# A change to a kernel

A Trainium2 kernel in Tile. Each change is traced through the code before it is run; then its result is given, and at the end why.

## The inputs

From the reference program:

~~~python
D_MODEL = 1024
BATCH = 1
SEQ = 1024
DEPTH = 2
N_MIXERS = 2
N_LRU_LAYERS = (DEPTH + N_MIXERS - 1) // N_MIXERS
N_RWKV_LAYERS = DEPTH // N_MIXERS
D_RNN = 1280
LRU_BLOCKS = 10
LRU_BLOCK = D_RNN // LRU_BLOCKS
CONV_WIDTH = 4
LRU_C = 8.0
LRU_MIN_RAD = 0.9
LRU_MAX_RAD = 0.999
RW_HEAD = 64
RW_HEADS = D_MODEL // RW_HEAD
LORA_DECAY = 64
LORA_AAA = 64
LORA_MV = 32
LORA_GATE = 160
N_SHIFT_MIX = 6
RW_GN_EPS = 64e-5
D_FF = ((8 * D_MODEL // 3 + 255) // 256) * 256
D_PLE = 256
RMS_EPS = 1e-6
_first_inputs = first_inputs
_narrow_inputs = first_inputs
DEPTH_2 = 1
D_MIX = D_MODEL
D_SSM = D_MIX // 2
D_ATTN = D_MIX // 2
SSM_GROUP_CH = 16
SSM_GROUPS = D_SSM // SSM_GROUP_CH
SSM_STATE = 64
HEAD_DIM = 64
N_HEADS = D_ATTN // HEAD_DIM
KV_HEADS = 2
Q_PER_KV = N_HEADS // KV_HEADS
WINDOW = 128
BLOCK = 128
EPS = 1e-6
SPLIT_SIZES = (D_SSM, D_SSM, N_HEADS * HEAD_DIM, KV_HEADS * HEAD_DIM, KV_HEADS * HEAD_DIM, D_ATTN)
D_IN = sum(SPLIT_SIZES)
def setup_inputs(seed=0):
    out = dict(first_inputs(seed))
    for name, value in second_inputs(seed + 1).items():
        if name != "x":
            out[name + "_2"] = value
    return out
def setup_inputs(seed=0):
    import zlib
    import numpy as np
    out = dict(_drawn_inputs(seed))
    spreads = {}
    factors = {'ssm_b_glu_2': 8.0, 'attn_sinks_2': 3.68, 'pl_b_gate_2': 8.0}
    for name, (base, spread) in spreads.items():
        noise = np.random.default_rng([zlib.crc32(name.encode()), seed]).standard_normal(out[name].shape)
        drawn = base * np.exp(spread * noise) if base else spread * noise
        out[name] = jnp.asarray(drawn.astype(out[name].dtype))
    for name, factor in factors.items():
        out[name] = (out[name] * factor).astype(out[name].dtype)
    return out
~~~

## The kernel

This version passes the check below. Parts that the changes do not touch are left out, as marked.

~~~python
from collections import deque
from contextlib import ExitStack
from itertools import chain, islice
import concourse.bass as bass
import concourse.tile as tile
from concourse import mybir
from concourse.masks import make_identity
F32 = mybir.dt.float32
F32R = mybir.dt.float32r
I32 = mybir.dt.int32
AF = mybir.ActivationFunctionType
ALU = mybir.AluOpType
ADD, SUB, MUL, MAX = ALU.add, ALU.subtract, ALU.mult, ALU.max
# ... lines 14 to 16 left out
HALF = 512
# ... lines 18 to 22 left out
class Weights:
    def __init__(self, nc, ctx, tc, bufs=3, raw=2):
        self.nc = nc
        self.raw = ctx.enter_context(tc.tile_pool(name="wraw", bufs=raw))
        self.split = ctx.enter_context(tc.tile_pool(name="wsplit", bufs=bufs))
        self.nraw = raw
# ... lines 29 to 34 left out
    def _load(self, i):
        key, parts, kp, nk, m = self.jobs[i]
        t = self.raw.tile([128, 1024], F32, tag="wr", name="wr")
# ... lines 38 to 42 left out
    def _split(self, i):
        key, parts, kp, nk, m = self.jobs[i]
        t = self.loaded[i]
        hi = self.split.tile([128, 1024], F32R, tag="whi", name="whi")
        lo = self.split.tile([128, 1024], F32R, tag="wlo", name="wlo")
        s = (slice(0, kp), slice(0, nk * m))
        self.nc.scalar.copy(out=hi[s], in_=t[s])
        if kp < 128:
            s = (slice(64, 96), s[1])
            self.nc.vector.tensor_tensor(out=hi[s], in0=t[s], in1=f32(hi[s]), op=SUB)
        else:
            self.nc.vector.tensor_tensor(out=lo[s], in0=t[s], in1=f32(hi[s]), op=SUB)
# ... lines 55 to 79 left out
class Kernel:
# ... lines 81 to 122 left out
    def load_vecs(self, pool):
# ... lines 124 to 134 left out
        total = sum(n for _, n in chunks)
        self.vecs = self.const.tile([128, total], F32, name="vecs")
        base = 0
        for z, (cur, n) in enumerate(chunks):
# ... lines 139 to 150 left out
    def t512(self, tag, bufs=2, dt=F32, n=HALF, pool=None):
# ... lines 152 to 167 left out
    def split(self, hi, lo, src):
        self.nc.scalar.copy(out=hi, in_=src)
        self.nc.vector.tensor_tensor(out=lo, in0=src, in1=f32(hi), op=SUB)
    def split3(self, out, src, q):
        self.nc.scalar.copy(out=out[0:96, :], in_=src[0:96, :])
        r = slice(32 * q, 32 * q + 32)
        self.nc.vector.tensor_tensor(out=out[r, :], in0=src[r, :], in1=f32(out[r, :]), op=SUB)
# ... lines 175 to 179 left out
    def norm_add(self, s, k, half, h=None):
        self.norm_split(s, k, half, h)
        self.norm_sq(s, k, half)
    def norm_split(self, s, k, half, h=None):
# ... lines 184 to 186 left out
        hi = s["pool"][half].tile([128, HALF], F32R, tag=f"hi{k}_{half}", name="hgh")
        lo = s["pool"][half].tile([128, HALF], F32R, tag=f"lo{k}_{half}", name="hgl")
        nc.scalar.activation(out=hi, in_=h, func=AF.Copy, scale=g)
        nc.vector.scalar_tensor_tensor(out=lo, in0=h, scalar=g, in1=f32(hi), op0=MUL, op1=SUB)
# ... lines 191 to 194 left out
        if half not in s["acc"]:
# ... lines 196 to 203 left out
    def norm_rstd(self, s, half):
# ... lines 205 to 208 left out
        nc.scalar.activation(out=r, in_=p, func=AF.Sqrt, scale=1.0 / D, bias=self.epsc)
# ... lines 210 to 224 left out
    def load_x(self, yp):
# ... lines 226 to 229 left out
        for half in range(2):
            for c in range(2):
                for t in range(4):
                    if t < 3:
                        a = yp.tile([128, HALF], F32, tag=f"y{'hl'[c]}{t}_{half}", name="xt")
# ... lines 235 to 239 left out
            if half == 0:
                self.W.prefetch()
                next(vecs)
        for half in range(2):
            for k in range(KD):
# ... lines 245 to 251 left out
                if half == 0 and k == 0:
                    next(vecs)
# ... lines 254 to 256 left out
        yield from vecs
# ... lines 258 to 272 left out
    def hawk_consts(self, pool):
        nc = self.nc
        tt = nc.vector.tensor_tensor
        v10 = lambda n, o=0: self.vecs[:, self.vcol[n] + o:self.vcol[n] + o + 10]
        self.cb = pool.tile([128, 10], F32, name="convb")
        tt(out=self.cb, in0=v10("lru_conv_w"), in1=v10("lru_conv_w", 10), op=ADD)
        for q in (20, 30):
            tt(out=self.cb, in0=self.cb, in1=v10("lru_conv_w", q), op=ADD)
        tt(out=self.cb, in0=self.cb, in1=v10("lru_b_in", 10), op=MUL)
        tt(out=self.cb, in0=self.cb, in1=v10("lru_conv_b"), op=ADD)
# ... lines 283 to 286 left out
        nc.scalar.activation(out=t[0], in_=t[0], func=AF.Exp, scale=-1.0)
# ... lines 288 to 300 left out
    def hawk(self, yp):
        def ht(tag, bufs=2, dt=F32, n=HALF):
# ... lines 303 to 305 left out
        tt, act = nc.vector.tensor_tensor, nc.scalar.activation
# ... lines 307 to 311 left out
        def rec_product(j, half, w):
# ... lines 313 to 317 left out
            R = ht("hR", 2, n=HALF + 3)
            if half == 0:
                nc.vector.tensor_scalar(out=R[:, 0:3], in0=self.ones[:, 0:3], scalar1=self.v("lru_b_in", 10 + j),
                                        scalar2=-1.0, op0=MUL, op1=MUL)
            else:
                nc.vector.tensor_copy(out=R[:, 0:3], in_=st[j, 0]["R"][:, HALF:HALF + 3])
            tt(out=R[:, 3:], in0=p, in1=n0["rstd"][half], op=MUL)
            st[j, half] = {"R": R}
        def rec_conv(j, half):
            R = st[j, half]["R"]
            X = ht("hX", 2)
            cw = self.vcol["lru_conv_w"]
            nc.vector.tensor_scalar(out=X, in0=R[:, 0:HALF], scalar1=self.vecs[:, cw + j:cw + j + 1],
                                    scalar2=self.cb[:, j:j + 1], op0=MUL, op1=ADD)
            for q in range(1, 4):
                c = cw + 10 * q + j
                nc.vector.scalar_tensor_tensor(out=X, in0=R[:, q:q + HALF], scalar=self.vecs[:, c:c + 1],
                                               in1=X, op0=MUL, op1=ADD)
            xh, xl = ht("hxh", 2, F32R), ht("hxl", 2, F32R)
            self.split(xh, xl, X)
            st[j, half].update(X=X, xs=(xh, xl))
# ... lines 339 to 346 left out
        def bd_weights(j):
            t = ht("wb", 1, n=256)
            for q, n in enumerate(("lru_w_gate_a", "lru_w_gate_x")):
# ... lines 350 to 353 left out
        def bd_gates(j, w):
            for half in range(2):
# ... lines 356 to 363 left out
                nc.gpsimd.tensor_tensor(out=s["i"], in0=s["i"], in1=s["X"], op=MUL)
            for half in range(2):
                s = st[j, half]
                act(out=s["b"], in_=s["r"], func=AF.Tanh, scale=self.hc[:, j:j + 1])
        def bd_decay(j):
            for half in range(2):
                s = st[j, half]
                act(out=s["a"], in_=s["r"], func=AF.Exp, scale=self.hc[:, j:j + 1])
                act(out=s["r"], in_=s["a"], func=AF.Square)
                nc.vector.scalar_tensor_tensor(out=s["b"], in0=s["r"], scalar=1.0, in1=s["b"], op0=ADD, op1=MUL)
            for half in range(2):
                b = st[j, half]["b"]
                act(out=b, in_=b, func=AF.Sqrt, scale=-1.0)
# ... lines 377 to 387 left out
        def bd_split(j, half):
            if j < 9:
                yh, yl = (yp.tile([128, HALF], F32R, tag=f"y{q}{j % 3}_{half}", name="y") for q in "hl")
# ... lines 391 to 411 left out
        def out_last(a):
            wq = [self.W.get(("hout", a, q)) for q in range(2)]
            for half in range(2):
                for m in range(8):
                    w = tuple(t[:, :, (m % 4) * 128:(m % 4 + 1) * 128] for t in wq[m // 4])
                    out_rows(a, m, half, w)
                    self.norm_add(self.n1, m, half)
                    yield
                self.norm_done(self.n1, half)
        x = self.load_x(yp)
        for _ in range(8):
            next(x)
        for j in range(11):
            if j < 10:
                w = self.W.get(("hrec", j))
            if j == 0:
                rec(0, 0, w)
                wg = self.W.get(("hgate", 0))
                yield from x
# ... lines 431 to 455 left out
            if j < 10:
                for a, q in self.HO.get(j, ()):
                    yield from outp(a, q)
            else:
                self.n1 = self.norm_begin(self.hg, lambda k: self.v("norm_ffn", k))
                yield from outp(6, 0)
                yield from outp(6, 1)
# ... lines 463 to 465 left out
        yield from out_last(8)
# ... lines 467 to 480 left out
    def ffn(self, i, nin, nout, mp, blocks):
        nc = self.nc
        tt = nc.vector.tensor_tensor
        for (a, e), halves in blocks:
            mid = {}
            for f in range(a, e):
                g = {}
                for u in range(2):
                    w = self.W.get(("fin", i, f, u, halves))
                    for half in halves:
                        p = self.psum()
                        self.mm3(p, w, self.xof(nin, half), 8)
                        self.run_deferred()
                        t = self.t512(f"f{u}_{half}", 1, pool=mp)
                        tt(out=t, in0=p, in1=nin["rstd"][half], op=MUL)
                        if u == 0:
                            nc.scalar.activation(out=t, in_=t, func=AF.Silu)
                            g[half] = t
                        else:
                            tt(out=t, in0=t, in1=g[half], op=MUL)
                            hi = mp.tile([128, HALF], F32R, tag=f"mh{f - a}_{half}", name="mh")
                            lo = mp.tile([128, HALF], F32R, tag=f"ml{f - a}_{half}", name="ml")
                            self.split(hi, lo, t)
                            mid[f - a, half] = (hi, lo)
                        yield
            last = e == 22
            for m in range(8):
                w = self.W.get(("fout", i, a, m, halves))
                for half in halves:
                    p = self.psum()
                    self.mm3(p, w, lambda k: mid[k, half], e - a)
                    self.run_deferred()
                    self.add_h(m, half, p)
                    if last:
                        self.norm_add(nout, m, half)
                        if m == 7:
                            self.norm_done(nout, half)
                    yield
    def load_p(self, r, src, pool, halves=(0, 1)):
        nc = self.nc
        for half in halves:
# ... lines 522 to 524 left out
            for k in range(2):
# ... lines 526 to 528 left out
                hi = pool.tile([128, HALF], F32R, tag=f"ph{k}_{half}", name="ph")
                lo = pool.tile([128, HALF], F32R, tag=f"pl{k}_{half}", name="pl")
                nc.scalar.copy(out=hi, in_=p)
                nc.vector.tensor_tensor(out=lo, in0=p, in1=f32(hi), op=SUB)
# ... lines 533 to 540 left out
    def ple(self, i, nin, pp, fin, halves, last=None, px=None):
        nc = self.nc
        tt = nc.vector.tensor_tensor
        ld = None
        if px is None:
            px = {}
            ld = self.load_p(px, self.i["p"][i, 0], pp, halves)
            next(ld)
        for m in range(8):
# ... lines 550 to 563 left out
            if m == 0 and ld is not None:
                for _ in ld:
# ... lines 566 to 577 left out
    RC = 0.6065306597126334
# ... lines 579 to 594 left out
    def rw_consts(self, pool):
# ... lines 596 to 618 left out
        self.dec = pool.tile([128, 2, 8, 8], F32, name="dec")
# ... lines 620 to 632 left out
        wk, wr, wv = r(i["rw_w_rkv"][0, 1]), r(i["rw_w_rkv"][0, 0]), r(i["rw_w_rkv"][0, 2])
# ... lines 634 to 646 left out
    def rw_shift(self, half, ap):
# ... lines 648 to 653 left out
        for k in range(8):
# ... lines 655 to 664 left out
            nc.gpsimd.tensor_tensor(out=d, in0=x[:, 0:HALF], in1=x[:, 1:], op=SUB)
# ... lines 666 to 680 left out
    def rw_proj(self, half, ap):
# ... lines 682 to 684 left out
        def at(tag, bufs=2, dt=F32, n=HALF):
# ... lines 686 to 690 left out
        for j in range(8):
# ... lines 692 to 694 left out
            nc.scalar.copy(out=t, in_=p)
            act(out=sq, in_=t, func=AF.Square, scale=self.v("rw_k_k", j))
# ... lines 697 to 705 left out
        def lora(name, c, r, f):
# ... lines 707 to 710 left out
            if f is None:
                nc.scalar.copy(out=lo[r, :], in_=p[0:64, :])
# ... lines 713 to 717 left out
        for j in range(8):
# ... lines 719 to 721 left out
            nc.scalar.copy(out=t, in_=p)
# ... lines 723 to 728 left out
        for f in range(4):
            w = [self.W.get(("rv", half, f, 0)), self.W.get(("rv", half, f, 1))]
            for q in range(4):
# ... lines 732 to 740 left out
                nc.scalar.copy(out=vt, in_=p[:, 0:256])
                nc.sync.dma_start(out=self.vD[half * 4 + q, :, f * 256:(f + 1) * 256], in_=vt)
                yield
        x = mix(5)
        for q, m in ((0, 128), (1, 32)):
            w = self.W.get(("rg1", half, q))
            p = self.psum()
            self.mm3(p[0:m, :], w, lambda k: x[k], 8, m=m)
            t = at("kt")
            act(out=t[0:m, :], in_=p[0:m, :], func=AF.Sigmoid)
            nc.sync.dma_start(out=self.sgD[q * 128:q * 128 + m, hs], in_=t[0:m, :])
            yield
    def rw_elem(self, half, ap):
        nc = self.nc
        tt, ts, stt, act = (nc.vector.tensor_tensor, nc.vector.tensor_scalar,
                            nc.vector.scalar_tensor_tensor, nc.scalar.activation)
        gtt = nc.gpsimd.tensor_tensor
        hs = slice(half * HALF, (half + 1) * HALF)
        def at(tag, bufs=2, dt=F32, n=HALF):
            return self.t512(tag, bufs, dt, n, ap)
        halves = (slice(0, 64), slice(64, 128))
        X, W2 = (at("xw", 1, F32R), at("xa", 1, F32R)), (at("w2", 1, F32R, 1024), at("a2", 1, F32R, 1024))
        wl = at("w2l", 1, F32R, 1024)
        raw = [ap.tile([128, 32, 32], F32, tag=t, name=t).rearrange("p a b -> p (a b)") for t in ("lnN", "lnT")]
        x = [at("t_s", 1), at("t_k", 1)]
        for e, n in ((0, "rw_w2"), (1, "rw_a2")):
            for r in halves:
                nc.sync.dma_start(out=x[e][r, :], in_=self.loD[halves[e], hs])
            for r in halves:
                nc.sync.dma_start(out=raw[e][r, :], in_=self.i[n][0])
        for e in range(2):
            nc.scalar.copy(out=X[e], in_=x[e])
            nc.scalar.copy(out=W2[e], in_=raw[e])
            r = halves[1 - e]
            tt(out=X[e][r, :], in0=x[e][r, :], in1=f32(X[e][r, :]), op=SUB)
            r = halves[e]
            tt(out=wl[r, :], in0=raw[e][r, :], in1=f32(W2[e][r, :]), op=SUB)
        yield
        lane = None
        v4 = lambda t: t.rearrange("p (a b c) -> p a b c", b=2, c=64)
        v3 = lambda t: t.rearrange("p (a b) -> p a b", b=128)
        def products(j, AR, KB, rk):
            pb = self.psum("g")
            for q in range(4):
                nc.tensor.matmul(pb[:, 2 * q:2 * q + 2], rk[:, q * 128:(q + 1) * 128], self.hsel[:, 0, 0:2],
                                 start=True, stop=True)
# ... lines 787 to 809 left out
        for j in range(8):
            kr, rr, nb = at("kr", 2), at("rr", 1), at("nb", 1)
            nc.sync.dma_start(out=kr, in_=self.kD[j, :, hs])
            nc.sync.dma_start(out=rr, in_=self.rD[j, :, hs])
            for e in range(2):
                nc.sync.dma_start(out=nb[e * 64:(e + 1) * 64, :],
                                  in_=self.rnD[2 * j + e:2 * j + e + 1, hs].to_broadcast([64, HALF]))
            pw, pa = self.psum("g"), self.psum("g")
            js = slice(j * 128, (j + 1) * 128)
            for e, p in enumerate((pw, pa)):
                nc.tensor.matmul(p, W2[e][:, js], X[e], start=True, stop=False)
            for e, p in enumerate((pw, pa)):
                nc.tensor.matmul(p, wl[halves[e], js], X[e][halves[e], :], start=False, stop=True)
            s, c, kk = at("t_s", 1), at("t_c", 1), at("t_k", 1)
            AR = ap.tile([128, 4, 4, 64], F32, tag="AR", name="AR", bufs=2)
            KB = ap.tile([128, 4, 4, 64], F32, tag="KB", name="KB", bufs=2)
            R, K = AR[:, :, 0:4:3, :], KB[:, :, 0:4:3, :]
            A, B = AR[:, :, 1:3, :], KB[:, :, 1:3, :]
            B3 = B.rearrange("p a b c -> p a (b c)")
            act(out=s, in_=pw, func=AF.Sigmoid, bias=self.v("rw_w0", j))
# ... lines 830 to 843 stand in the diff
            gtt(out=B, in0=B, in1=K, op=MUL)
            gtt(out=K, in0=K, in1=v4(kr), op=MUL)
            rk = at("t_r", 2)
            stt(out=rk, in0=rr, scalar=self.v("rw_r_k", j), in1=kr, op0=MUL, op1=MUL)
            gtt(out=R, in0=R, in1=v4(rr), op=MUL)
            nc.sync.dma_start(out=self.arD[half][j], in_=AR.rearrange("p a b c -> p (a b c)"))
            nc.sync.dma_start(out=self.kbD[half][j], in_=KB.rearrange("p a b c -> p (a b c)"))
            yield
            if late:
                products(*late)
                yield
            late = (j, AR, KB, rk)
            if j == 4:
# ... lines 857 to 871 stand in the diff
        X = ap.tile([128, 32, 32], F32, tag="lnT", name="lnT")
        P = ap.tile([128, 256], F32, tag="lnP", name="lnP", bufs=1)
        src = self.ntD[half].rearrange("je c s t -> (je c) s t")
        for d in range(2):
            nc.sync.dma_start(out=N[d * 64:(d + 1) * 64],
                              in_=src[b * 64:(b + 1) * 64, d * 32:(d + 1) * 32, d * 32:(d + 1) * 32])
        nc.gpsimd.memset(X, 0.0)
        nc.gpsimd.memset(X.rearrange("p t x -> p (t x)")[:, 0:1024:33], 1.0)
        yield
        yield from before
        for s in range(31):
            r, c = 31 - s, s + 1
            p = P[:, 0:r * c].rearrange("p (t x) -> p t x", x=c)
            nc.vector.tensor_tensor(out=p, in0=N[:, s, s + 1:32].unsqueeze(2).to_broadcast([128, r, c]),
                                    in1=X[:, s:s + 1, 0:c].to_broadcast([128, r, c]), op=MUL)
            nc.vector.tensor_tensor(out=X[:, s + 1:32, 0:c], in0=X[:, s + 1:32, 0:c], in1=p, op=ADD)
            yield
        XT = ap.tile([128, 32, 32], F32, tag="lnN", name="lnN")
        nc.vector.tensor_copy(out=XT, in_=X.rearrange("p t x -> p x t"))
        for d in range(2):
            nc.sync.dma_start(out=self.ttD[32 * d:32 * d + 32, b * 64:(b + 1) * 64, 32 * d:32 * d + 32].rearrange("x l t -> l x t"),
                              in_=XT[d * 64:(d + 1) * 64])
        nc.sync.dma_start(out=self.t1D[half][:, b * 64:(b + 1) * 64, :].rearrange("t l x -> l t x"), in_=X[0:64])
        yield
    def rw_b(self, half, bp):
        nc = self.nc
        tt = nc.vector.tensor_tensor
        mm = nc.tensor.matmul
        self.lnw = bp.tile([128, D], F32, name="lnw")
        nc.gpsimd.dma_start(out=self.lnw, in_=self.i["rw_ln_w"].to_broadcast([128, D]))
        st = {}
        def odd(t, e, a=0, n=16):
            return t.rearrange("p (h v) -> p h v", v=64)[:, a + e:a + n:2, :]
        def load(c):
            s = st.setdefault(c, {})
            AR = bp.tile([128, 8, 128], F32, tag="AR", name="AR", bufs=2)
            nc.sync.dma_start(out=AR, in_=self.arD[half][:, :, c * 128:(c + 1) * 128].rearrange("j p x -> p j x"))
            KB, src = bp.tile([128, 8, 128], F32, tag="KB", name="KB", bufs=2), self.kbD[half]
            r = self.hp(c % 2)
            nc.sync.dma_start(out=KB[r], in_=src[:, r, c * 128:(c + 1) * 128].rearrange("j p x -> p j x"))
# ... lines 912 to 932 left out
        def merge(cp):
# ... lines 934 to 942 left out
            X = bp.tile([128, 512], F32, tag="mX", name="mX", bufs=1)
            for sd in range(2):
                r = slice(sd * 64 + 32, sd * 64 + 64)
                nc.scalar.copy(out=X[r, :], in_=p[r, :])
            p = pp[:, 1, :]
            for h in range(16):
                for sd in range(2):
                    r = sd * 64
                    mm(p[r:r + 32, h * 32:h * 32 + 32], X[r + 32:r + 64, h * 32:h * 32 + 32],
                       TT[r + 32:r + 64, h, 32:64], start=True, stop=True)
            for sd in range(2):
                r = slice(sd * 64, sd * 64 + 32)
                nc.scalar.copy(out=TT[r, :, 32:64], in_=p[r, :].rearrange("p (h t) -> p h t", t=32))
# ... lines 956 to 970 left out
        def kbt(c):
# ... lines 972 to 974 left out
            for g in range(2):
# ... lines 976 to 978 left out
                nc.scalar.copy(out=s["KT"][:, g * 512:(g + 1) * 512], in_=p)
# ... lines 980 to 987 left out
        for c in range(8):
# ... lines 989 to 992 left out
            G, AR, KT, ST = s["G"], s["AR"], s["KT"], s["ST"]
# ... lines 994 to 998 left out
            for g in range(2):
# ... lines 1000 to 1009 left out
                for e in range(2):
                    (nc.scalar.copy if e == 0 else nc.vector.tensor_copy)(
# ... lines 1012 to 1014 left out
            for g in range(2):
# ... lines 1016 to 1019 left out
                for e in range(2):
                    (nc.scalar.copy if e == 0 else nc.vector.tensor_copy)(out=odd(ST[ru[e], :], e, 8 * g, 8),
# ... lines 1022 to 1024 left out
            for g in range(2):
# ... lines 1026 to 1032 left out
                tt(out=Sv, in0=Sv, in1=self.dec[:, half, c, 4 * g:4 * g + 4].unsqueeze(2).to_broadcast([128, 4, 64]),
# ... lines 1034 to 1044 left out
            for g in range(2):
# ... lines 1046 to 1049 left out
                for e in range(2):
                    nc.scalar.copy(out=odd(Y[self.hp(c % 2), :], e, 8 * g, 8),
# ... lines 1052 to 1061 left out
        for _ in range(7):
# ... lines 1063 to 1068 left out
    def rw_gn(self, half, cp, Y, V, bp):
        nc = self.nc
        tt = nc.vector.tensor_tensor
# ... lines 1072 to 1076 left out
        nc.vector.tensor_reduce(out=m, in_=h3(Y), axis=mybir.AxisListType.X, op=ADD)
        nc.vector.tensor_scalar(out=m, in0=m, scalar1=1.0 / 64, scalar2=None, op0=MUL)
        tt(out=h3(Y), in0=h3(Y), in1=bc(m), op=SUB)
        nc.scalar.activation(out=q, in_=Y, func=AF.Square)
        nc.vector.tensor_reduce(out=m, in_=h3(q), axis=mybir.AxisListType.X, op=ADD)
        nc.scalar.activation(out=m, in_=m, func=AF.Sqrt, scale=1.0 / 64, bias=self.gneps)
        tt(out=Y, in0=Y, in1=self.lnw, op=MUL)
        nc.vector.reciprocal(out=m, in_=m)
        tt(out=h3(Y), in0=h3(Y), in1=bc(m), op=MUL)
        tt(out=Y, in0=Y, in1=V, op=ADD)
        o = bp.tile([128, 8, 128], F32, tag="gq", name="gq", bufs=1)
        pp = self.psum2()
        for g in range(2):
# ... lines 1090 to 1093 left out
            nc.scalar.copy(out=o[:, 4 * g:4 * g + 4, :], in_=p.rearrange("p (j x) -> p j x", x=128))
# ... lines 1095 to 1124 left out
    def rw_c(self, half, op, nout, qs):
        nc = self.nc
        tt = nc.vector.tensor_tensor
# ... lines 1128 to 1131 left out
        for j in range(8):
            if j % 2 == 0 and len(self.qt) <= j // 2:
                next(qs)
            qt = self.qt[j // 2][:, j % 2, :]
            p = self.psum()
            (wh, wl), (w3, _) = (tuple(t[:, 0, j * 128:(j + 1) * 128] for t in a) for a in w)
            pairs = ((wh, sh), (wh, sl), (wl, sh), (w3[0:96], s3[0:96, :]))
            for n, (a, x) in enumerate(pairs):
                nc.tensor.matmul(p, a, x, start=n == 0, stop=n == 3)
            nc.vector.scalar_tensor_tensor(out=qt, in0=qt, scalar=self.v("rw_ln_b", j), in1=p, op0=ADD, op1=MUL)
            hi, lo = (op.tile([128, HALF], F32R, tag=f"{q}{j}_{half}", name="o") for q in ("hi", "lo"))
# ... lines 1143 to 1166 left out
    def acc_exp(self, out, x, tp, shape):
        ts, tt, stt = self.nc.vector.tensor_scalar, self.nc.vector.tensor_tensor, self.nc.vector.scalar_tensor_tensor
# ... lines 1169 to 1172 left out
        ts(out=n, in0=n, scalar1=magic, scalar2=None, op0=SUB)
# ... lines 1174 to 1178 left out
        tt(out=p, in0=p, in1=r, op=MUL)
        tt(out=p, in0=p, in1=r, op=ADD)
# ... lines 1181 to 1183 left out
        tt(out=out, in0=p, in1=ni.bitcast(F32), op=MUL)
    def acc_sincos(self, so, co, z, tp, shape):
        ts, tt, stt = self.nc.vector.tensor_scalar, self.nc.vector.tensor_tensor, self.nc.vector.scalar_tensor_tensor
# ... lines 1187 to 1189 left out
        ts(out=n, in0=n, scalar1=magic, scalar2=None, op0=SUB)
# ... lines 1191 to 1193 left out
        tt(out=w, in0=r, in1=r, op=MUL)
        ts(out=s, in0=w, scalar1=-1.9515295891e-4, scalar2=8.3321608736e-3, op0=MUL, op1=ADD)
        tt(out=s, in0=s, in1=w, op=MUL)
        stt(out=s, in0=s, scalar=-1.6666654611e-1, in1=w, op0=ADD, op1=MUL)
        tt(out=s, in0=s, in1=r, op=MUL)
        tt(out=s, in0=s, in1=r, op=ADD)
        ts(out=c, in0=w, scalar1=2.443315711809948e-5, scalar2=-1.388731625493765e-3, op0=MUL, op1=ADD)
        tt(out=c, in0=c, in1=w, op=MUL)
        stt(out=c, in0=c, scalar=4.166664568298827e-2, in1=w, op0=ADD, op1=MUL)
        tt(out=c, in0=c, in1=w, op=MUL)
# ... lines 1204 to 1207 left out
        ts(out=m, in0=m, scalar1=magic, scalar2=None, op0=SUB)
# ... lines 1209 to 1211 left out
        tt(out=r, in0=a, in1=b, op=ADD)
        ts(out=w, in0=r, scalar1=-1.0, scalar2=1.0, op0=MUL, op1=ADD)
        ts(out=b, in0=m, scalar1=2.0, scalar2=None, op0=ALU.is_equal)
        tt(out=a, in0=a, in1=b, op=ADD)
# ... lines 1216 to 1223 left out
    def cmul(self, out, a, b, t, eng=None):
# ... lines 1225 to 1227 left out
        e(out=out[0], in0=out[0], in1=t, op=SUB)
# ... lines 1229 to 1231 left out
    def s5_prep(self, tp):
        nc, i = self.nc, self.i
        tt, ts = nc.vector.tensor_tensor, nc.vector.tensor_scalar
# ... lines 1235 to 1250 left out
        for _ in range(8):
            yield
        for t, n in ((lr, "ssm_lam_re_2"), (li, "ssm_lam_im_2")):
            raw = raws[n]
            p = self.aux()
            self.pin(nc.tensor.transpose(p[:, 0:16], raw, self.ident[0:16, 0:16]))
# ... lines 1257 to 1267 left out
        tt(out=zr, in0=lr, in1=step, op=MUL)
        tt(out=zi, in0=li, in1=step, op=MUL)
# ... lines 1270 to 1274 left out
        tt(out=pw[1][0], in0=er, in1=cz, op=MUL)
        tt(out=pw[1][1], in0=er, in1=sz, op=MUL)
# ... lines 1277 to 1283 left out
        tt(out=t0, in0=er, in1=er, op=MUL)
        tt(out=self.rho, in0=t0, in1=t0, op=MUL)
# ... lines 1286 to 1290 left out
        tt(out=den, in0=lr, in1=lr, op=MUL)
        tt(out=t0, in0=li, in1=li, op=MUL)
        tt(out=den, in0=den, in1=t0, op=ADD)
# ... lines 1294 to 1296 left out
        tt(out=f[0], in0=nr, in1=lr, op=MUL)
        tt(out=t0, in0=ni, in1=li, op=MUL)
        tt(out=f[0], in0=f[0], in1=t0, op=ADD)
        tt(out=f[1], in0=ni, in1=lr, op=MUL)
        tt(out=t0, in0=nr, in1=li, op=MUL)
        tt(out=f[1], in0=f[1], in1=t0, op=SUB)
        for q in range(2):
            tt(out=f[q], in0=f[q], in1=den, op=MUL)
        for _ in range(8):
            yield
        for a in range(4):
# ... lines 1308 to 1313 left out
            for t, n in zip(cq, ("ssm_c_re_2", "ssm_c_im_2")):
                src = i[n][0].rearrange("g c n -> (g c) n").rearrange("(t r) n -> t r n", r=128)
                raw = tp.tile([128, 128], F32, tag="craw", name="craw", bufs=1)
                for g in range(2):
                    nc.sync.dma_start(out=raw[:, g * 64:(g + 1) * 64], in_=src[a])
                p = self.aux()
                nc.tensor.transpose(p[:, 0:128], raw, self.ident)
# ... lines 1321 to 1325 left out
            for b in range(2):
                yield from self.s5_pairs(tp, 4 * a + 2 * b, [t[:, 2 * b:2 * b + 2] for t in bq],
                                         [t[:, 2 * b:2 * b + 2] for t in cq], f, pw, npi, blk, nblk, dT)
                yield from self.s5_rot(tp, 4 * a + 2 * b, u)
    def s5_pairs(self, tp, p0, bq, cq, f, pw, npi, blk, nblk, dT):
        nc = self.nc
        tt, ts = nc.vector.tensor_tensor, nc.vector.tensor_scalar
# ... lines 1333 to 1343 left out
        of = lambda X, b: [t[:, :, b] for t in X]
# ... lines 1345 to 1351 left out
        for p in range(2):
# ... lines 1353 to 1356 left out
            nc.scalar.copy(out=M[:, 0:2, :], in_=ps[:, 0:256].rearrange("p (a b) -> p a b", b=128))
            for q in range(2):
                nc.scalar.copy(out=M[:, 2 + q, :], in_=f2(XC[q][:, p, 1:5]))
# ... lines 1360 to 1365 left out
            kk = tp.tile([32, 128], F32, tag="kk", name="kk", bufs=1)
            nc.scalar.copy(out=kk, in_=pk[0:32, 0:128])
            tt(out=kk[:, 0:32], in0=kk[:, 0:32], in1=dg, op=ADD)
            nc.vector.memset(M[:, 4, :], 0.0)
            for q in range(4):
                nc.vector.tensor_copy(out=M[32 * q:32 * q + 32, 4, 32 * q:128], in_=kk[:, 0:128 - 32 * q])
# ... lines 1372 to 1398 left out
        for n, c0, tiles in self.B2:
# ... lines 1400 to 1403 left out
        for half in range(2):
            for m in range(4):
                W.add(("glu", half, m), [(0, 4, wglu[:, :, sl(m)])], 128, 4, 128)
        for half in range(2):
            for m in range(8):
                W.add(("b2o", half, m), [(0, 8, wout[:, :, sl(m)])], 128, 8, 128)
        for half in range(2):
# ... lines 1411 to 1421 left out
    def b2_norm_in(self, s, k, half):
# ... lines 1423 to 1426 left out
        if k == 0:
            s["acc2"][half] = self.t512(f"rf{half}", 1, pool=s["npool"])
            nc.scalar.activation(out=s["acc2"][half], in_=h, func=AF.Square, scale=g)
        else:
            q = self.t512("sq")
            nc.scalar.activation(out=q, in_=h, func=AF.Square, scale=g)
# ... lines 1433 to 1436 left out
    def b2_norm_rstd(self, s, half):
        nc = self.nc
        p1, p2 = (self.aux() for _ in range(2))
# ... lines 1440 to 1456 left out
    def b2_proj(self, s, bp, names):
        nc = self.nc
        tt = nc.vector.tensor_tensor
        for n, c0, tiles in self.B2:
            if n not in names:
                continue
            for m in range(tiles):
                w = self.W.get(("b2" + n, m))
                for half in range(2):
# ... lines 1466 to 1474 left out
                    elif n == "k":
                        tt(out=self.KT[0][:, hs], in0=p, in1=rs, op=MUL)
                        for a in range(2):
                            nc.scalar.copy(out=self.KT[1][(1 - a) * 64:(2 - a) * 64, hs],
                                           in_=self.KT[0][a * 64:(a + 1) * 64, hs])
                    elif n == "v":
# ... lines 1481 to 1485 left out
                        nc.scalar.copy(out=self.Vt[:, 4 * half:4 * half + 4, :], in_=p.rearrange("p (a b) -> p a b", b=128))
# ... lines 1487 to 1492 left out
    def u_chunks(self):
        nc = self.nc
        n = 0
        for half in range(2):
            for q in range(4):
                r = slice(32 * q, 32 * q + 32)
                for t in range(4):
                    (nc.scalar.copy if n % 2 else nc.vector.tensor_copy)(
# ... lines 1501 to 1505 left out
    def s5(self, bp):
        nc = self.nc
        tt, gt = nc.vector.tensor_tensor, nc.gpsimd.tensor_tensor
        S2, S1 = [128, 2, 256], [128, 2, 255]
        def states(p):
# ... lines 1511 to 1523 left out
            gt(out=t1[:, 1, :], in0=t1[:, 1, :], in1=t2[:, 0, :], op=SUB)
# ... lines 1525 to 1532 left out
            gt(out=h[:, 0, 1:256], in0=t1[:, 0, 0:255], in1=t2[:, 1, 0:255], op=SUB)
# ... lines 1534 to 1571 left out
    def attn(self, bp):
        nc = self.nc
        tt, ts, stt, act = (nc.vector.tensor_tensor, nc.vector.tensor_scalar,
                            nc.vector.scalar_tensor_tensor, nc.scalar.activation)
        self.attn_consts(bp)
        X = mybir.AxisListType.X
        def scores(n, g):
# ... lines 1579 to 1594 left out
            nc.vector.tensor_reduce(out=mx, in_=sc[:, :, s0:], axis=X, op=MAX)
            tt(out=mx, in0=mx, in1=sink, op=MAX)
            ts(out=nm, in0=mx, scalar1=-1.0, scalar2=None, op0=MUL)
            tt(out=es, in0=sink, in1=mx, op=SUB)
            act(out=es, in_=es, func=AF.Exp)
            for h in range(4):
                act(out=sc[:, h, s0:], in_=sc[:, h, s0:], func=AF.Exp, bias=nm[:, h:h + 1],
# ... lines 1602 to 1606 left out
        def probs(n, g, sc, order):
# ... lines 1608 to 1610 left out
            for h in range(0, 4, 2):
# ... lines 1612 to 1617 left out
                nc.scalar.copy(out=pT[:, h:h + 2, 0:nb, :],
                               in_=p[:, 0:2 * nb * 128].rearrange("p (a b c) -> p a b c", a=2, b=nb))
            return n, g, nb, pT
        def values(n, g, nb, pT):
# ... lines 1622 to 1628 left out
            nc.scalar.copy(out=self.O[:, 2 * g:2 * g + 2, n * 128:(n + 1) * 128],
# ... lines 1630 to 1641 left out
    def mix_in(self, xp, hg, m, half, src, sig=None):
        tt = self.nc.vector.tensor_tensor
# ... lines 1644 to 1647 left out
        tt(out=z, in0=z, in1=src, op=MUL)
        hi, lo = (self.t512(f"{q}{m}_{half}", 1, F32R, pool=hg[half]) for q in ("hi", "lo"))
# ... lines 1650 to 1666 left out
    def b2_out(self, op, s, half):
        nc = self.nc
        stt = nc.vector.scalar_tensor_tensor
        for m in range(8):
# ... lines 1671 to 1674 left out
            for n, k in enumerate(order):
# ... lines 1676 to 1680 left out
            t = self.t512(f"mo{m}_{half}", 1, pool=op)
            nc.scalar.copy(out=t, in_=p)
# ... lines 1683 to 1694 left out
    def b2_res(self, hg, half):
# ... lines 1696 to 1699 left out
        nc.scalar.activation(out=r, in_=p, func=AF.Sqrt, scale=1.0 / D, bias=self.epsc)
        nc.vector.reciprocal(out=r, in_=r)
        for k in range(8):
# ... lines 1703 to 1705 left out
            hi, lo = (self.t512(f"{q}{k}_{half}", 1, F32R, pool=hg[half]) for q in ("hi", "lo"))
# ... lines 1707 to 1710 left out
    def b2_gate(self, px, tp, half):
        nc = self.nc
        tt = nc.vector.tensor_tensor
        for m in range(8):
# ... lines 1715 to 1726 left out
            nc.scalar.copy(out=o, in_=p)
# ... lines 1728 to 1731 left out
    def new_h(self, pool, halves=(0, 1)):
        for k in range(KD):
            for half in halves:
                self.h[k, half] = pool.tile([128, HALF], F32, tag=f"h{k}_{half}", name="h")
# ... lines 1736 to 1740 left out
    def both(*gens):
        gens = [list(g) if isinstance(g, tuple) else [g, 1] for g in gens]
        done = [0.0] * len(gens)
        while gens:
            i = min(range(len(gens)), key=lambda q: (done[q] + 1) / gens[q][1])
            try:
                next(gens[i][0])
                done[i] += 1
                yield
            except StopIteration:
                del gens[i], done[i]
    def pool(self, name, side="left"):
        return self.tc.tile_pool(name=name, bufs=1, reuse_waits="tile", side=side)
    def run(self):
        def go(g):
            for _ in g:
                pass
        with ExitStack() as ctx:
# ... lines 1759 to 1762 left out
            self.block1(go)
    def rw_norm_in(self, k, half):
# ... lines 1765 to 1775 left out
        if k == 7:
            def f():
# ... lines 1778 to 1780 left out
                nc.scalar.activation(out=r, in_=p, func=AF.Sqrt, scale=1.0 / D, bias=self.epsc)
                nc.vector.reciprocal(out=r, in_=r)
            self.deferred.append(f)
    def block1(self, go):
        both, blocks = self.both, self.ffn_blocks
        f0 = [(4 * q, min(4 * q + 4, 22)) for q in range(4)] + [(16, 19), (19, 22)]
        f0 = [blocks(f0[:1], 0, 1) + blocks(f0[1:], 0), blocks(f0[1:2], 1), blocks(f0[2:4], 1), blocks(f0[4:], 1)]
        f1 = [(4 * q, 4 * q + 4) for q in range(4)] + [(16, 19), (19, 22)]
        f1 = [blocks(f1[:2], 0), blocks(f1[2:4], 0), blocks(f1[4:5], 0), blocks(f1[:5], 1), blocks(f1[5:], 0, 1)]
        self.hawk_weights()
        self.ffn_weights(0, f0[0])
        self.ple_weights(0, (0,))
        self.ffn_weights(0, f0[1])
        self.rw_weights_proj(0)
        self.ffn_weights(0, f0[2] + f0[3])
# ... lines 1796 to 1798 left out
        self.ffn_weights(1, f1[0] + f1[1] + f1[2])
        self.rw_weights_c(1)
        self.ffn_weights(1, f1[3] + f1[4])
        self.ple_weights(1, (0, 1))
        self.b2_weights()
        with ExitStack() as es:
# ... lines 1805 to 1810 left out
            with self.pool("y") as yp:
                go(self.hawk(yp))
            n1, n2 = self.n1, self.norm_begin(hg, lambda k: self.v("norm_ple", k))
            with self.pool("mid") as mp, self.pool("s5prep", "right") as sp:
                go(both((self.ffn(0, n1, n2, mp, f0[0]), 104), (self.s5_prep(sp), 138)))
            with self.pool("pp") as pp:
                go(self.ple(0, n2, pp, self.rw_norm_in, (0,)))
            right.close()
            self.rw_consts(right.enter_context(self.pool("rst", "right")))
            xs = ExitStack()
            with self.pool("mid") as mp:
                f = self.ffn(0, n1, n2, mp, f0[1])
                next(f)
                go(both((f, 15), (self.rw_shift(0, xs.enter_context(self.pool("xn", "right"))), 20)))
            psum.close()
            rw, rwb = dict(mm=3, g=3, zy0=1, zy1=1), dict(mm=2, gg=2, zy0=1, zy1=1)
            self.psum_pools(psum, "mm", **rw)
            with self.pool("proj", "right") as pp:
                go(self.rw_proj(0, pp))
# ... lines 1830 to 1836 stand in the diff
                with self.pool("pp") as pp:
                    yield from self.ple(0, n2, pp, self.rw_norm_in, (1,))
            r, n = rest(), 0
            psum.close()
            self.psum_pools(psum, "mm", **rwb)
            with self.pool("rwb", "right") as bp:
                for i, _ in enumerate(self.rw_b(0, bp)):
                    while n < i * 39 / 43:
                        next(r, None)
                        n += 1
            psum.close()
            self.psum_pools(psum, "mm", **rw)
            xp = xs.enter_context(self.pool("xn", "right"))
            with self.pool("sg", "right") as sp:
                self.rw_sg(0, sp)
                go(r)
                left.close()
                hs = ExitStack()
                hg = {0: es.enter_context(self.pool("hg0"))}
                self.new_h(hs.enter_context(self.pool("h0")), (0,))
                n1 = self.norm_begin(hg, lambda k: self.v("norm_ffn", 8 + k))
                n2 = self.norm_begin(hg, lambda k: self.v("norm_ple", 8 + k))
                with self.pool("c0") as cp:
                    q = self.rw_q(0, cp, 4)
                    go(q)
                    c = self.rw_c(0, hg[0], n1, q)
                    for _ in range(6):
                        next(c)
                    self.run_deferred()
                    go(both((c, 12), (self.rw_shift(1, xp), 20)))
            with self.pool("proj") as pp:
# ... lines 1868 to 1874 stand in the diff
                with self.pool("rwb", "right") as bp:
                    f = chain(self.ffn(1, n1, n2, mp, f1[1]), self.ffn(1, n1, n2, mp, f1[2]))
                    go(both((self.rw_b(1, bp), 44), (islice(f, 36), 36)))
                psum.close()
                self.psum_pools(psum, "mm", **rw)
                right.close()
                hg[1] = es.enter_context(self.pool("hg1", "right"))
                b2n = es.enter_context(self.pool("b2n", "right"))
                self.new_h(hs.enter_context(self.pool("h1", "right")), (1,))
                for _ in range(4):
                    next(f)
                cs = ExitStack()
                sp = cs.enter_context(self.pool("sg", "right"))
                self.rw_sg(1, sp)
                q = self.rw_q(1, sp, 2)
                for _ in range(2):
                    next(q)
                go(f)
            psum.close()
            self.psum_pools(es)
            with self.pool("c1") as cp:
                go(self.rw_c(1, cp, n1, q))
            cs.close()
            with self.pool("mid") as mp:
                go(self.ffn(1, n1, n2, mp, f1[3]))
            s = self.b2_norm_begin(hg, b2n)
            with self.pool("pp") as pp:
                with self.pool("mid") as mp:
                    f = self.ffn(1, n1, n2, mp, f1[4])
                    px = {}
                    go(both((self.load_p(px, self.i["p"][1, 0], pp), 3), (f, 16)))
                go(self.ple(1, n2, pp, lambda m, half: self.b2_norm_in(s, m, half), (0, 1),
                            lambda k, half: self.norm_split(s, k, half), px))
            hs.close()
            self.block2(go, s, hg)
    def block2(self, go, s, hg):
        both = self.both
        with ExitStack() as es:
# ... lines 1913 to 1920 left out
            with self.pool("u0", "right") as up:
                self.attn_dist(adp, up)
                self.u0 = [up.tile([128, 4, HALF], F32, name=f"u0_{half}") for half in range(2)]
                go(self.b2_proj(s, bp, ("u",)))
                c = self.u_chunks()
                for _ in range(6):
                    next(f)
                    next(c, None)
                go(c)
            with self.pool("s5", "right") as sp:
                s5 = self.s5(sp)
                next(s5)
                for i, _ in enumerate(s5):
                    if i % 5 in (1, 3):
                        next(f)
            self.O = bp.tile([128, 4, T], F32, name="O", tag="U")
            with self.pool("attn", "right") as sp:
                a = self.attn(sp)
                next(a)
                with self.tc.issue_after(self.s5_last.ins), self.tc.issue_after(self.sc_last.ins):
                    for _ in range(2):
                        next(f)
                n = 0
                for i in a:
                    n += 1
                    if n in (1, 10, 17, 24, 31, 38):
                        next(f)
                    elif n == 46:
                        go(f)
            ab.close()
            self.mx, self.mixed, self.macc = {}, {}, {}
            with self.pool("glu", "right") as xp:
# ... lines 1953 to 1955 left out
                for half in range(2):
                    go(self.b2_mix(xp, hg, half))
# ... lines 1958 to 1964 left out
            go(both((self.b2_out(op, s, 0), 8), (self.load_p(px, self.i["p_2"][0, 0], pp), 3)))
            go(both(self.b2_out(op, s, 1), self.b2_res(hg, 0)))
            go(both(self.b2_gate(px, tp, 0), self.b2_res(hg, 1)))
            go(self.b2_gate(px, tp, 1))
# ... lines 1969 to 1979 left out
def kernel(**inputs):
    import numpy as np
    import concourse.bacc as bacc
    from concourse.bass_utils import run_bass_kernel_spmd
# ... lines 1984 to 1994 left out
~~~

## The check

Each version is built for the chip and then run in the instruction-level simulator with its race detector on. The run must end, and the outputs must be finite and agree with the reference within bounds. A version can fail by a data race, a semaphore race, a deadlock, NaN or inf, wrong values, a read of memory that it has not written, or a refusal by the build. The simulator fills memory that was never written with NaN and refuses most reads of bytes that still belong to an earlier tile. Tile gives a tile its slot at its first write; tiles of one tag take their slots in the order in which the code first writes them, while other ready work may be reordered; a deadlock over slots is found when the kernel is built.

## Change 1, to the kernel above

~~~diff
--- before.py
+++ after.py
@@ -830,14 +830,13 @@
             act(out=B, in_=v4(pa), func=AF.Sigmoid, bias=self.v("rw_a0", j))
             nc.vector.tensor_tensor_scan(out=c, data0=self.rst.rearrange("p a b -> p (a b)"), data1=s, initial=0.0,
                                          op0=MUL, op1=ADD)
-            gtt(out=s, in0=c, in1=s, op=SUB)
             act(out=R, in_=v4(c), func=AF.Exp, scale=-self.RC)
             act(out=K, in_=v4(c), func=AF.Exp, scale=self.RC)
-            act(out=A, in_=v4(s), func=AF.Exp, scale=-self.RC)
-            nc.vector.tensor_copy(out=self.dec[:, half, :, j:j + 1].rearrange("p (a b) c -> p a b c", b=2),
+            nc.scalar.copy(out=self.dec[:, half, :, j:j + 1].rearrange("p (a b) c -> p a b c", b=2),
                                   in_=R[:, :, :, 63:64])
             stt(out=kk, in0=kr, scalar=self.v("rw_k_k", j), in1=nb, op0=MUL, op1=MUL)
-            tt(out=A, in0=A, in1=v4(kk), op=MUL)
+            nc.scalar.copy(out=A[:, :, :, 0:1], in_=v4(kk)[:, :, :, 0:1])
+            tt(out=A[:, :, :, 1:64], in0=R[:, :, :, 0:63], in1=v4(kk)[:, :, :, 1:64], op=MUL)
             act(out=v4(nb), in_=B, func=AF.Identity, scale=self.v("rw_k_a", j), bias=self.ka1[:, j:j + 1])
             tt(out=kr, in0=nb, in1=kr, op=MUL)
             stt(out=B3, in0=v3(kk), scalar=-1.0, in1=B3, op0=MUL, op1=MUL)
@@ -857,15 +856,14 @@
                 lane = self.rw_lanes(half, 0, ap)
                 next(lane)
             elif j > 4:
-                for _ in range(11):
-                    next(lane, None)
+                for _ in range(5):
+                    next(lane)
         products(*late)
         yield
         lane = self.rw_lanes(half, 1, ap, lane)
-        for _ in range(2):
-            next(lane)
-            yield
-        yield from lane
+        for n, _ in enumerate(lane):
+            if n % 2 == 0:
+                yield
     def rw_lanes(self, half, b, ap, before=()):
         nc = self.nc
         N = ap.tile([128, 32, 32], F32, tag="lnN", name="lnN")
@@ -1830,7 +1828,7 @@
             xs.close()
             with self.pool("mid") as mp:
                 with self.pool("elem", "right") as ep:
-                    go(both((self.rw_elem(0, ep), 50), (self.ffn(0, n1, n2, mp, f0[2]), 32)))
+                    go(both((self.rw_elem(0, ep), 44), (self.ffn(0, n1, n2, mp, f0[2]), 32)))
             def rest():
                 with self.pool("mid") as mp:
                     yield from self.ffn(0, n1, n2, mp, f0[3])
@@ -1868,7 +1866,7 @@
                 go(self.rw_proj(1, pp))
             xs.close()
             with self.pool("mid") as mp, self.pool("elem", "right") as ep:
-                go(both((self.rw_elem(1, ep), 50), (self.ffn(1, n1, n2, mp, f1[0]), 32)))
+                go(both((self.rw_elem(1, ep), 44), (self.ffn(1, n1, n2, mp, f1[0]), 32)))
             with self.pool("mid") as mp:
                 psum.close()
                 self.psum_pools(psum, "mm", **rwb)
~~~

### Trace

1. The hunks in order.
 - Hunk 1 (`rw_elem`): `gtt(out=s, in0=c, in1=s, op=SUB)` and the Exp into A go. The copy into `self.dec` moves from Vector to Scalar. A is filled by a Scalar copy at position 0 and a Vector multiply of `R[..., 0:63]` by `kk[..., 1:64]`. Buffers: tag AR (bufs=2), `t_s`, `t_c`, `t_k`, and `dec`.
 - Hunk 2 (`rw_elem`): for j > 4 the lane generator advances 5 times instead of 11, and the tail drains `lane` with a yield on every second item. Tags: `lnN`, `lnT`, `lnP`.
 - Hunks 3 and 4: the `both` weights for `rw_elem` go from 50 to 44.

2. Algebra of A. The old value was exp(-RC*(c-s))*kk. The scan computes c[t] = rst[t]*c[t-1] + s[t], so c-s equals rst[t]*c[t-1]. Inside a chunk of 64 this is c[t-1], whose exponential is R[t-1].
 - At t=1: A = R[0]*kk[1]. At t=32: R[31]*kk[32]. At t=63: R[62]*kk[63]. At t=0: exp(0)*kk[0] = kk[0], provided rst is 0 there.
 - The fill of `rst` is left out. The printed lines read the chunk decay at `R[:, :, :, 63:64]` and view chunks with c=64, which agrees with a reset every 64 positions. The values agree on that reading.

3. Shapes and operand rules. R is `AR[:, :, 0:4:3, :]`, with free steps 256, 192, 1 and counts 4, 2, 63 after slicing. Out has steps 256, 64, 1 and `kk` has 128, 64, 1. Is three free dimensions legal for a tensor_tensor? The Trainium skill's scalar-operand page names the layout as three 3-D patterns, and the SBUF page carries the partitions apart from the step pairs. The kept line `gtt(out=K, in0=K, in1=v4(kr), op=MUL)` already has the unmergeable steps 256, 192, 1 in the same instruction. All operands are SBUF F32 starting at partition 0, so the Vector quadrant warning does not apply.

4. The Scalar copies. The `dec` copy has shape [128,4,2,1] on both sides. The A copy is [128,4,2,1] on both sides too. Scalar reads and writes SBUF, and F32 stays F32. `kk` is written by the `stt` on the line just before the A copy, so the read has a writer. Position 0 and positions 1 to 63 together cover all 64 of A before the DMA to `arD`.

5. Order around R. The new multiply reads R on Vector, and later `gtt(out=R, in0=R, in1=v4(rr), op=MUL)` overwrites it on Pool. In program order the read comes first and both name the tile AR, so a dependency is recorded. The same holds for the `dec` copy reading position 63. Its neighbours on Scalar are the Exp into K before it and the A copy after it; the read of R behind the Exp that wrote it is tracked as well. `s` is no longer overwritten, and no printed later line reads it. Hunk 1 closes clean.

6. The yields of one `rw_lanes` generator: one after the memsets, then those of `before`, then 31 in the loop s = 0..30, then one last. With `before=()` this is 33.
 - Old schedule: 1 at j=4, then 11 at each of j=5, 6, 7, so 34 calls of next. The 33 yields are used up, and the 34th ends the generator under the default None. Lane 0 was wholly traced, `XT` and its DMAs included, before lane 1 was created.
 - New schedule: 1 + 5*3 = 16 calls. Call 1 is the setup and calls 2 to 16 are s = 0..14. `next(lane)` without a default is safe, since 16 < 33. Left over: s = 15..30, then `XT` and the output DMAs.

7. The tail: `lane = self.rw_lanes(half, 1, ap, lane)` and `for n, _ in enumerate(lane)`. The first step of lane 1 runs to its first yield. It traces the DMAs into its N (N1, tag `lnN`), the memsets of its X (X1, tag `lnT`), and only then `yield from before`, which traces s = 15..30 of lane 0 on N0 and X0, followed by `XT = ap.tile([128, 32, 32], F32, tag="lnN", name="lnN")` (XT0).

8. How many slots do these tags have? `pool` opens `tile_pool(name=name, bufs=1, ...)`, and `ep` is `self.pool("elem", "right")`. The tiles N, X and XT carry no `bufs`, unlike AR and KB with bufs=2. So `lnN` has one slot and `lnT` has one slot.
 - First-write order on `lnN`: old raw, N0, XT0, N1, XT1; new raw, N0, N1, XT0, XT1.
 - First-write order on `lnT`: raw, X0, X1 in both.

9. Can N1 get the slot? It needs every reader of N0 to finish, the last being lane 0's s=30 multiply. Those Vector operations use N0, X0 and P0, none of which needs N1. So N1 alone could be served late, and the early trace is only a wait.

10. X1 next. `nc.gpsimd.memset(X, 0.0)` is X1's first write and needs X0 released. X0's accessors include `nc.vector.tensor_copy(out=XT, in_=X.rearrange(...))` and the DMA to `t1D`. So X1 waits for the copy into XT0.

11. XT0 next. Its first write is that same copy. It wants the single `lnN` slot, and its turn comes after N1. N1 is released after its last reader, lane 1's `in0=N[:, s, s + 1:32]` at s=30. Each lane 1 multiply also has `in1=X[:, s:s + 1, 0:c]`, which is X1. So XT0 waits for lane 1's loop, lane 1's loop waits for X1, and X1 waits for XT0's copy. The cycle is XT0 -> N1 release -> X1 -> X0 release -> XT0.

12. Does reordering of ready work break it? The members of the cycle are never ready: two slot waits and two data dependencies hold whatever the queue order. Taking XT0 ahead of N1 would break it, but tiles of one tag take their slots in the order of first writes in the code. `lnP` adds nothing, because P1 is first written after lane 0's last use of P0.

13. Remaining hunks: 44 against 50 only changes the interleave ratio in `both`, and `go` still drains every generator. The cycle lies inside the elem pool and does not depend on the ratio. It arises for half 0 and again for half 1.

14. Weighing. The arithmetic of hunk 1 holds on the printed lines, with the fill of `rst` unseen. The shortened lane advance leaves lane 0 unfinished when lane 1 claims `lnN` and `lnT`, each with one slot. That closes a wait cycle on every schedule, met when slots are assigned at build, before any value is computed. The forecast is a deadlock found by the build.

Verdict before the run: it deadlocks (chance of passing: 4 in 100).

### Result

The version deadlocked.

~~~text
DeadlockException: Deadlock detected!
Tile lnT_11760 (needed by I-11764, InstMemset from kernel.py::876) is waiting for a slot of tag 'lnT' (without tag= or offset=, a tile's tag is its name) of pool 'elem' (bufs=1); all of that tag's slots are held by lnT_11350.
Tile lnN_11964 (needed by I-11965, InstTensorCopy from kernel.py::888) is waiting for a slot of tag 'lnN' (without tag= or offset=, a tile's tag is its name) of pool 'elem' (bufs=1); all of that tag's slots are held by lnN_11759.
Tile wr_15080 (needed by I-15081, InstDMACopy from kernel.py::41) is waiting for a slot of tag 'wr' (without tag= or offset=, a tile's tag is its name) of pool 'wraw' (bufs=2); all of that tag's slots are held by wr_14966, wr_15026.
Tile whi_15076 (needed by I-15078, InstTensorCopy from kernel.py::49) is waiting for a slot of tag 'whi' (without tag= or offset=, a tile's tag is its name) of pool 'wsplit' (bufs=3); all of that tag's slots are held by whi_14838, whi_14962, whi_15022.
If the tiles on a line above must be live at the same time, raise bufs= for their tag or give some of them another tag.
  line 1989, in kernel: with tile.TileContext(nc, schedule_with_timeline_sim=True) as tc:
~~~

## Trying a fix

Step 11 has the cycle: lnT_11760 is X1's memset (876) behind X0 (lnT_11350), and lnN_11964 is XT0's copy (888) behind N1 (lnN_11759). Lines wr and whi likely follow. Lane 0 must end before lane 1 starts; ordering them needs no unseen space.

~~~diff
--- before.py
+++ after.py
@@ -861,6 +861,5 @@
         products(*late)
         yield
-        lane = self.rw_lanes(half, 1, ap, lane)
-        for n, _ in enumerate(lane):
+        for n, _ in enumerate(chain(lane, self.rw_lanes(half, 1, ap))):
             if n % 2 == 0:
                 yield
~~~

The chain runs lane 0's remaining 17 yields, then lane 1's 33, so lane 1's body starts only afterwards. First writes on lnN become N0, XT0, N1, XT1, and X1 follows X0's last readers. The total stays 50 steps and 25 yields, and both slots keep their size. The remaining risk is that the wr and whi lines are a second fault, or that the unseen fill of rst spoils A; both seem small. Chance of passing: 92 in 100.

The patched version passed the check.

The pass confirms the lane cycle as the fault and that the `wr` and `whi` lines followed from it; the patched version was not run on a chip. The patch cures the fault and keeps the change's 5 advances. It gives up lane 1's early load into N, which now waits for lane 0's `XT` to leave the slot. "Lane 0 must end before lane 1 starts" is too strong: a second `lnN` slot would also break the cycle.

## Why change 1 failed

The rule, from the check's description: a tile takes its slot at its first write, and tiles of one tag take slots in code order. With bufs=1, every tile of a tag has to be released before the next is written. Before the change, 11 advances at each of j = 5, 6 and 7 exhausted lane 0, so `yield from before` was empty and all of lane 0's first writes, `XT` included, stood before lane 1's.

On a chip. The build stops while the instructions are being ordered, so no program exists and nothing reaches a chip.

The trace in hindsight. The forecast of a deadlock was right, and by the true cause; steps 6 to 11 decided it. Step 12 holds too: the order of first writes bars taking XT0 ahead of N1. Step 7 is worded loosely: lane 1's first `yield` stands before `yield from before`, so its first step traces only the DMAs and the memsets, and s = 15..30 of lane 0 belong to later steps; the order of first writes is the same. Step 2 rested on the left-out fill of `rst`. The deadlock does not test that, but the patched version keeps the new A lines, so its pass supports the reading. The same pass supports the shapes of step 3 in the build and the simulator.

To carry over. When a change makes a generator stop earlier before a second one is started around it, list the first writes of each shared tag in the new trace order and check them against `bufs`. A later tile may wait for a slot that the unfinished part will free, but it must not hold a slot that this part still needs for a tile of its own while its own release waits for that part.
